# A change to a kernel

A Trainium2 kernel in Tile. Each change is traced through the code before it is run; then its result is given, and at the end why.

## The inputs

From the reference program:

~~~python
D_MODEL = 1024
BATCH = 1
SEQ = 1024
DEPTH = 1
GRID_W = 64
CTX_LEN = 256
D_MIX = D_MODEL
GLA_WIDTH = D_MIX // 2
POOL_WIDTH = D_MIX - GLA_WIDTH
GLA_HEADS = 4
GLA_DV = GLA_WIDTH // GLA_HEADS
GLA_DK = GLA_DV // 2
GLA_QK = GLA_HEADS * GLA_DK
GATE_RANK = 16
GATE_NORMALIZER = 16.0
GLA_CHUNK = 64
POOL_GROUPS = 4
POOL_GC = POOL_WIDTH // POOL_GROUPS
POOL_WINDOWS = (2, 4, 8, 16)
N_EXPERTS = 32
TOP_K = 4
D_FF = D_MODEL
SWIGLU_LIMIT = 7.0
SWIGLU_ALPHA = 1.702
EXPERT_BLOCK = 128
N_MOD = 6
EPS = 1e-6
D_IN = 2 * GLA_QK + 2 * GLA_WIDTH + 2 * GATE_RANK + POOL_WIDTH
SPLIT_POINTS = (GLA_QK, 2 * GLA_QK, 2 * GLA_QK + GLA_WIDTH, 2 * GLA_QK + 2 * GLA_WIDTH,
                2 * GLA_QK + 2 * GLA_WIDTH + GATE_RANK, 2 * GLA_QK + 2 * GLA_WIDTH + 2 * GATE_RANK)
kernel_name = "hybrid_gla_pool_moe_diffusion_layer"
_drawn_inputs = setup_inputs
def setup_inputs(seed: int = 0) -> dict:
    key = jax.random.key(seed)
    ks = jax.random.split(key, 32)
    nrm = lambda k, shp, s: jax.random.normal(k, shp, jnp.float32) * s
    L, D, E = DEPTH, D_MODEL, N_EXPERTS
    return {
        "x": nrm(ks[0], (BATCH, SEQ, D), 1.0),
        "c": nrm(ks[1], (BATCH, D), 1.0),
        "ctx": nrm(ks[2], (BATCH, CTX_LEN, D), 1.0),
        "c_ctx": nrm(ks[3], (D,), 1.0),
        "w_ada": nrm(ks[4], (L, D, N_MOD * D), 0.5 * D ** -0.5),
        "b_ada": nrm(ks[5], (L, N_MOD * D), 0.02),
        "norm_mix_w": 1.0 + nrm(ks[6], (L, D), 0.02),
        "norm_mlp_w": 1.0 + nrm(ks[7], (L, D), 0.02),
        "w_in": nrm(ks[8], (L, D, D_IN), D ** -0.5),
        "w_gk_f": nrm(ks[9], (L, GATE_RANK, GLA_QK), GATE_RANK ** -0.5),
        "b_gk_f": jax.random.uniform(ks[10], (L, GLA_QK), jnp.float32, -2.0, 4.0),
        "w_gk_b": nrm(ks[11], (L, GATE_RANK, GLA_QK), GATE_RANK ** -0.5),
        "b_gk_b": jax.random.uniform(ks[12], (L, GLA_QK), jnp.float32, -2.0, 4.0),
        "gla_norm_w": 1.0 + nrm(ks[13], (L, GLA_DV), 0.02),
        "w_pool": nrm(ks[14], (L, POOL_GROUPS, POOL_GC, POOL_GC), POOL_GC ** -0.5),
        "pool_scale": 1.0 + nrm(ks[15], (L, POOL_WIDTH), 0.1),
        "w_out": nrm(ks[16], (L, D_MIX, D), D_MIX ** -0.5),
        "w_router": nrm(ks[17], (L, D, E), D ** -0.5),
        "b_router": nrm(ks[18], (L, E), 0.01),
        "w_gu": nrm(ks[19], (L, E, D, 2 * D_FF), D ** -0.5),
        "b_gu": nrm(ks[20], (L, E, 2 * D_FF), 0.02),
        "w_down": nrm(ks[21], (L, E, D_FF, D), D_FF ** -0.5),
        "b_down": nrm(ks[22], (L, E, D), 0.02),
        "final_norm_w": 1.0 + nrm(ks[23], (D,), 0.02),
    }
def setup_inputs(seed=0):
    import zlib
    import numpy as np
    out = dict(_drawn_inputs(seed))
    spreads = {}
    factors = {'norm_mix_w': 4.972,
     'norm_mlp_w': 11.794,
     'gla_norm_w': 8.0,
     'b_router': 24.069,
     'b_gu': 23.692,
     'b_down': 64.0,
     'final_norm_w': 8.638,
     'pool_scale': 2.725}
    for name, (base, spread) in spreads.items():
        noise = np.random.default_rng([zlib.crc32(name.encode()), seed]).standard_normal(out[name].shape)
        drawn = base * np.exp(spread * noise) if base else spread * noise
        out[name] = __import__('jax').numpy.asarray(drawn.astype(out[name].dtype))
    for name, factor in factors.items():
        out[name] = (out[name] * factor).astype(out[name].dtype)
    return out
~~~

## The kernel

This version passes the check below. Parts that the changes do not touch are left out, as marked.

~~~python
from contextlib import ExitStack
import numpy as np
import concourse.bass as bass
import concourse.tile as tile
from concourse import mybir
from concourse._compat import with_exitstack
F32 = mybir.dt.float32
F32R = mybir.dt.float32r
BF16 = mybir.dt.bfloat16
I32 = mybir.dt.int32
U32 = mybir.dt.uint32
AF = mybir.ActivationFunctionType
ALU = mybir.AluOpType
PSUM = bass.MemoryType.PSUM
ET = mybir.EngineType
P = 128
D = 1024
KT = D // P
NTOK = 1024
NCTX = 256
NT = NTOK // P
GW = 64
NE = 32
# ... lines 24 to 26 left out
CAPR = 32
# ... lines 28 to 44 left out
def tile_hybrid_layer(ctx: ExitStack, tc: tile.TileContext, x, c, ctx_in, c_ctx, w_ada, b_ada, norm_mix_w,
# ... lines 46 to 54 left out
    V, S, G = nc.vector, nc.scalar, nc.gpsimd
# ... lines 56 to 60 left out
        def matmul(self, *a, **k):
            i = nc.tensor.matmul(*a, **k)
            if self.strict:
                tc.keep_in_program_order(i)
# ... lines 65 to 68 left out
    T = InOrder()
    def ld(dst, src):
        tc.keep_in_program_order(nc.sync.dma_start(dst, src))
    def pool(name, **kw):
        return tc.tile_pool(name=name, bufs=kw.pop("bufs", 1), reuse_waits="tile", **kw)
# ... lines 74 to 83 left out
    MS = [mix[:, 2048 * i:2048 * i + 2048] for i in range(4)]
# ... lines 85 to 88 left out
    G.iota(ti, pattern=[[1, P]], base=0, channel_multiplier=-1)
# ... lines 90 to 92 left out
    V.tensor_scalar(ident, tms, 0.0, None, op0=ALU.is_equal)
    ones = cp.tile([P, P], F32, name="ones")
# ... lines 95 to 110 left out
        T.matmul(o, lh, rh, start=start, stop=False)
        T.matmul(o, lh, rl, start=False, stop=False)
        T.matmul(o, ll, rh, start=False, stop=stop)
# ... lines 114 to 144 left out
    tp = inp.enter_context(pool("tp", bufs=2))
# ... lines 146 to 156 left out
        per = 1024 // n
# ... lines 158 to 277 left out
    def later(n, fn):
        todo.append((tick[0] + n, fn))
# ... lines 280 to 305 left out
    V.tensor_tensor(cs_, cs_, cc, op=ALU.mult)
# ... lines 307 to 323 left out
        V.tensor_scalar(xt, xt, rs, None, op0=ALU.mult)
# ... lines 325 to 337 left out
    def ada0(q):
        pg = bank("w")
# ... lines 340 to 348 left out
        rows = tp.tile([P, 512], F32, name="rows", tag="full")
# ... lines 350 to 361 left out
        V.tensor_tensor(sc, sc, bc(0), op=ALU.mult)
        V.tensor_tensor(sh, m[:, :, 0:2], bc(8), op=ALU.add)
        V.tensor_tensor(sh, m[:, :, 64:66], sh, op=ALU.add)
    def ada_chunk(n):
# ... lines 366 to 374 left out
        if k == KT - 1:
            pg = bank("w")
            for j in range(4):
                T.matmul(pg[32 * j:32 * j + 32], ones[:, 0:32], a[:, 512 * j:512 * j + 512], start=True, stop=True)
            rows = tp.tile([P, 512], F32, name="rows", tag="full")
# ... lines 380 to 391 left out
    at = [kp.tile([P, 2, 2, P], F32, name=f"at{d}") for d in range(2)]
# ... lines 393 to 438 left out
        S.activation(gl, gl, AF.Exp, scale=-1.0)
        S.activation(gl, gl, AF.Ln, bias=1.0)
# ... lines 441 to 483 left out
    def s_state(j):
# ... lines 485 to 502 left out
        def f_sp(b):
            if lat:
                sps[b] = wk.tile([P, 2, P], F32, name="sp", tag=f"sp{b}", bufs=1)
                for p in range(2):
                    S.activation(sps[b][:, p], Sd[:, p], AF.Copy, scale=es[:, p, b:b + 1])
# ... lines 508 to 518 left out
    def s_out(j):
# ... lines 520 to 525 left out
        for p in range(2):
            for hh in range(2):
                T.matmul(pO[hh][:, p * P:(p + 1) * P], at[d][:, hh, p],
                         vv[:, t, (2 * p + hh) * P:(2 * p + hh + 1) * P],
                         start=(p == 0), stop=False, skip_group_check=True)
        for p in range(2):
            for hh, b in ((0, 0), (1, 1), (0, 1), (1, 0)):
                hs, bs = slice(64 * hh, 64 * hh + 64), slice(64 * b, 64 * b + 64)
                T.matmul(pO[hh][bs, p * P:(p + 1) * P], qt[hs, p, bs], sps[b][hs, p],
                         start=False, stop=(p == 1), skip_group_check=True)
        ov = o_tile(t).rearrange("p (a h v) -> p h a v", a=2, h=2)
        for hh in range(2):
            src = pO[hh][:, :256].rearrange("p (a v) -> p a v", a=2)
            if t not in seen:
                S.activation(ov[:, hh], src, AF.Copy)
# ... lines 541 to 547 left out
    def finish0(t):
# ... lines 549 to 554 left out
        G.tensor_tensor(rs, sq, nhalf[:, :4], op=ALU.pow)
        FN[t] = rs
    def finish1(t):
        rs = FN.pop(t)
        for h in range(4):
            hs = slice(h * P, (h + 1) * P)
# ... lines 561 to 588 left out
    def pool_points(pb):
        ca = pb.tile([P, RH, 80], F32, name="ca")
        ra = pb.tile([P, 31, GW], F32, name="ra")
        for gi in (3, 2, 1, 0):
# ... lines 593 to 596 left out
            G.memset(ra[:, 0:lo_], 0.0)
            if w > 2:
                G.memset(ra[:, lo_ + RH:wrr], 0.0)
                G.memset(ca[:, :, 0:lo_ - 1], 0.0)
            if w > 4:
                G.memset(ca[:, :, lo_ + GW:n], 0.0)
            dst = ca if w > 2 else ra[:, lo_:lo_ + RH]
            G.tensor_tensor(dst[:, :, lo_:lo_ + GW - 1], src[:, :, 0:GW - 1], src[:, :, 1:GW], op=ALU.add)
            G.tensor_copy(dst[:, :, lo_ - 1:lo_], src[:, :, 0:1])
            if w > 2:
                G.tensor_copy(dst[:, :, lo_ + GW - 1:lo_ + GW], src[:, :, GW - 1:GW])
            yield
            s = 2
            while s < w:
                n -= s
                dst = ra[:, lo_:lo_ + RH] if 2 * s == w else ca[:, :, :n]
                G.tensor_tensor(dst, ca[:, :, :n], ca[:, :, s:s + n], op=ALU.add)
# ... lines 614 to 626 left out
            V.tensor_tensor(poolT[:, gi], res, poolT[:, gi], op=ALU.subtract)
# ... lines 628 to 630 left out
    S.activation(wrh, wr, AF.Copy)
    V.tensor_tensor(wrl, wr, wrh.bitcast(F32), op=ALU.subtract)
    def hidden(rows, which):
        kdone = [0]
        def upto(n):
            while kdone[0] < min(KT, n):
                hidden_k(rows, which, kdone[0])
                kdone[0] += 1
        return upto
    def ev_q(tok):
        def ev(j, p):
            if j < 2:
                S.activation(qT[:, j, tok], p, AF.Copy, scale=0.125)
            else:
                V.tensor_copy(kT[:, j - 2, tok], p)
        return ev
    def ev_v(t0):
        return lambda j, p: S.activation(vr[:, t0 + j], p, AF.Copy)
    def ev_g(t0):
        def ev(j, p):
            sgm = tp.tile([P, 512], F32, name="sgm", tag="full")
# ... lines 652 to 655 left out
        return ev
    def ev_p(tok):
        return lambda j, p: V.tensor_copy(poolT[:, j, tok], p)
    tokA, tokB = slice(0, 512), slice(512, 1024)
# ... lines 660 to 667 left out
    for k in range(KT):
# ... lines 669 to 672 left out
        _, wh, wl = next_unit()
        fl = (k == 0, k == KT - 1)
        for j in range(2):
            cs = slice(j * P, (j + 1) * P)
            mm3(pk_[j][:, :NCTX], wh[:, 0, cs], wl[:, 0, cs], hi[:, k, :NCTX], lo[:, k, :NCTX], *fl)
        for j in range(2):
            cs = slice(j * P, (j + 1) * P)
            mm3(pv_[j], hi[:, k, cs], lo[:, k, cs], wh[:, 0, 256:], wl[:, 0, 256:], *fl)
    for j in range(2):
        V.tensor_copy(kcT[:, j], pk_[j][:, :NCTX])
        S.activation(vcr[:, j], pv_[j], AF.Copy)
    proj_r(NCTX, [(0, slice(0, 128), slice(512, 640)), (64, slice(128, 256), slice(512, 640))])
# ... lines 685 to 690 left out
    def mix_to(half, n):
        while mdone.setdefault(half, 0) < min(n, KT):
            s = mdone[half]
            pm = bank("t")
            if s < 4:
# ... lines 696 to 698 left out
                S.activation(hi[:, s], pm, AF.Copy)
                V.tensor_tensor(lo[:, s], pm, hi[:, s].bitcast(F32), op=ALU.subtract)
            else:
# ... lines 702 to 704 left out
                S.activation(hi[:, s], pm, AF.Copy, scale=wnc)
                V.scalar_tensor_tensor(lo[:, s], pm, wnc, hi[:, s].bitcast(F32), op0=ALU.mult, op1=ALU.subtract)
# ... lines 707 to 710 left out
    pb = inp.enter_context(pool("pb"))
    ppt = pool_points(pb)
    credit = [0.0]
    def weave(gen, m=0, ada=True):
        n = R1.pop(0) if R1 else 0
        for _ in gen:
# ... lines 717 to 720 left out
            for _ in range(m):
# ... lines 722 to 725 left out
    T.strict = True
# ... lines 727 to 729 left out
    proj_r(512, [(0, tokA, slice(0, 512))])
    weave(block("R", 512, 512, ev_v(0)))
    for i in range(4):
        ld(rowsB[i], xr[(4 + i) * P:(5 + i) * P, :])
# ... lines 734 to 737 left out
    proj_r(512, [(64, slice(0, 512), slice(0, 512))])
    written.add("qk")
    wpl = gp.tile([P, 4, P], F32, name="wpl", tag="wrp")
    ld(wpl, w_pool[0].rearrange("g c d -> c g d"))
    psb = tp.tile([P, 512], F32, name="psb", tag="full")
    ld(psb, pool_scale[0:1, :].broadcast_to([P, 512]))
    G.tensor_tensor(wpl, wpl, psb.rearrange("p (g d) -> p g d", g=4), op=ALU.mult)
    weave(block("R", 512, 512, ev_v(4)))
    written.add("v")
    for dst in (acc, h2d):
        for r0, n in ((NTOK, P), (NTOK + P, PAD - P)):
            ld(dst[r0:r0 + n].rearrange("r (a b) -> r a b", b=P), ones[:n, None, :].to_broadcast([n, D // P, P]))
# ... lines 750 to 754 left out
    for i, r in enumerate(rowsA):
        ld(r, xr[i * P:(i + 1) * P, :])
# ... lines 757 to 760 left out
    def pre_g(kd):
        hidA(kd + 4)
        if kd >= 4:
            for _ in ppt:
# ... lines 765 to 770 left out
    written.add("g")
    for _ in ppt:
        pass
    inp.close()
    rp = ctx.enter_context(pool("rp", side="right"))
# ... lines 776 to 782 stand in the diff
    itmp = tabT.rearrange("p h t -> p (h t)")[:, :CAP].bitcast(I32)
    G.iota(itmp, pattern=[[1, CAP]], base=0, channel_multiplier=0)
    V.tensor_copy(io, itmp)
    pcols = rp.tile([P, 2], F32, name="pcol")
    pcol = pcols[:, 0:1]
    tcol = rp.tile([P, 2, NT], F32, name="tcol")
    for i, w in enumerate((P, 4 * P)):
        for j, t in enumerate(SEQ):
            G.memset(tcol[:, i, j:j + 1], float(w * t))
    pci = rp.tile([P, 1], I32, name="pci")
    G.iota(pci, pattern=[[0, 1]], base=0, channel_multiplier=1)
    V.tensor_copy(pcol, pci)
    V.tensor_scalar(pcols[:, 1:2], pcol, 4.0, None, op0=ALU.mult)
    jcol = rp.tile([P, 1], F32, name="jcol")
    for j in range(4):
        V.memset(jcol[32 * j:32 * j + 32], float(j))
    emod = rp.tile([P, 1], F32, name="emod")
    V.scalar_tensor_tensor(emod, jcol, -32.0, pcol, op0=ALU.mult, op1=ALU.add)
    rsel = rp.tile([P, 2, 8], F32, name="rsel")
    rhot = rp.tile([P, 8], BF16, name="rhot")
    V.scalar_tensor_tensor(rsel[:, 0], io[:, 0:8], -4.0, emod.to_broadcast([P, 8]), op0=ALU.mult, op1=ALU.add)
    V.tensor_scalar(rsel[:, 1], rsel[:, 0], 0.0, None, op0=ALU.is_ge)
# ... lines 805 to 810 stand in the diff
    dcol = rp.tile([P, 3], F32, name="dcol")
    V.tensor_scalar(scol[:, 0:1], pcol, 4096.0, None, op0=ALU.add)
    V.tensor_scalar(dcol[:, 0:1], pcol, float(NTOK), None, op0=ALU.add)
    for g in range(2):
        V.tensor_scalar(scol[:, 1 + g:2 + g], emod, 4096.0 + CAP0 + CAPR * g, None, op0=ALU.add)
        V.tensor_scalar(dcol[:, 1 + g:2 + g], emod, float(NTOK + CAP0 + CAPR * g), 4.0, op0=ALU.add, op1=ALU.mult)
    lt = rp.tile([P, P], BF16, name="lt")
    V.tensor_scalar(lt, tms, 0.0, None, op0=ALU.is_gt)
    V.scalar_tensor_tensor(lt, ident, -4096.0, lt, op0=ALU.mult, op1=ALU.add)
    onb = rp.tile([P, P], BF16, name="onb")
    V.memset(onb, 1.0)
    mb = rp.tile([P, NT, NE], BF16, name="mb")
    pre = rp.tile([P, NT + 1, NE], BF16, name="pre")
    V.memset(pre[:, 0], 4096.0 / P)
    linc = rp.tile([NE, NE], F32, name="linc")
    V.tensor_scalar(linc, tms[:NE, :NE], 0.0, None, op0=ALU.is_ge)
    capc = rp.tile([NE, 1], F32, name="capc")
    capt = rp.tile([NE, 1], F32, name="capt")
    V.tensor_scalar(capc, pcol[:NE], float(NREM), float(CAPR), op0=ALU.is_lt, op1=ALU.mult)
    V.tensor_scalar(capt, pcol[:NE], 1.0, float(CAPR), op0=ALU.is_lt, op1=ALU.mult)
    V.tensor_tensor(capc, capc, capt, op=ALU.add)
# ... lines 832 to 848 stand in the diff
    ld(wrt, w_router[0].rearrange("(k p) e -> p k e", p=P))
    brt = bp.tile([P, NE], F32, name="brt")
    ld(brt, b_router[0:1, :].broadcast_to([P, NE]))
    m24 = bp.tile([24, P], F32, name="m24")
    for i, src in enumerate((modd[2:4, :], modd[4:6, :])):
        ld(m24[8 * i:8 * i + 8], src.rearrange("a (k p) -> (a k) p", p=P))
    ld(m24[16:24], norm_mlp_w[0].rearrange("(k p) -> k p", p=P))
    cbr = bp.tile([P, NE], F32, name="cbr")
    def router_consts():
# ... lines 858 to 864 left out
        for k in range(KT):
            T.matmul(pb_[:, :NE], m[:, k:k + 1].to_broadcast([P, P]), wrt[:, k], start=(k == 0), stop=(k == KT - 1))
        V.tensor_tensor(cbr, pb_[:, :NE], brt, op=ALU.add)
        V.tensor_tensor(wrt, wrt, a2[:, :, None].to_broadcast([P, KT, NE]), op=ALU.mult)
# ... lines 869 to 878 left out
    def ev_out(half, cb):
        last = half == 0 and cb == 1
        def then(f, *a):
            if last:
                f(*a)
            else:
                later(1, lambda: f(*a))
        cs = slice(512 * cb, 512 * cb + 512)
        def ev(j, p):
# ... lines 888 to 896 left out
        def part1(t, j):
# ... lines 898 to 902 left out
            S.activation(hT, pp, AF.Copy)
# ... lines 904 to 910 left out
        def part2(t, j):
# ... lines 912 to 917 left out
            else:
# ... lines 919 to 921 left out
                if half == 0:
                    later(0 if j < 3 else 98, lambda: put_h2(t, j > 1))
        return ev
    def route(t):
# ... lines 926 to 933 left out
        V.tensor_tensor(eq, io[:, None, :NE].to_broadcast([P, TOPK, NE]),
                        ixf[:, :, None].to_broadcast([P, TOPK, NE]), op=ALU.is_equal)
        with nc.allow_low_precision(reason="zeros and ones, at most one of them set"):
            V.tensor_reduce(mb[:, i], eq.rearrange("p r e -> p e r"), axis=mybir.AxisListType.X, op=ALU.add)
        V.tensor_tensor(pre[:, i + 1], pre[:, i], mb[:, i], op=ALU.add)
        later(1 if t in OT[1] else 99, lambda: weights(i, m8, eq))
    def weights(i, m8, eq):
        ex = h2b["pool"].tile([P, TOPK], F32, name="ex", tag="ex", bufs=2)
        V.tensor_scalar(ex, m8[:, 0:TOPK], m8[:, 0:1], None, op0=ALU.subtract)
        sm = h2b["pool"].tile([P, 1], F32, name="sm", tag="sm", bufs=2)
        S.activation(ex, ex, AF.Exp, accum_out=sm)
        V.reciprocal(sm, sm)
        V.tensor_scalar(ex, ex, sm, None, op0=ALU.mult)
        V.tensor_tensor(eq, eq, ex[:, :, None].to_broadcast([P, TOPK, NE]), op=ALU.mult)
# ... lines 948 to 956 left out
    def put_h2(t, by_pool=False):
        u = h2b["pool"].tile([P, D], F32, name="h2", tag="h2", bufs=2)
        if by_pool:
            S.activation(u, h_rows(t), AF.Copy, scale=rsq[:, t:t + 1])
        for cs in (slice(0, 512), slice(512, 1024)):
            if by_pool:
                G.tensor_tensor(u[:, cs], u[:, cs], h2b["a2"][:, cs], op=ALU.mult)
                G.tensor_tensor(u[:, cs], u[:, cs], h2b["sh"][:, cs], op=ALU.add)
# ... lines 965 to 984 left out
    later(3, router_consts)
    weave(block("R", 512, 512, ev_out(1, 0), pre_mix(1), 4))
    for _ in gpt:
        pass
    T.strict = False
# ... lines 990 to 996 left out
    ld(nwb, norm_mlp_w[0:1, :].broadcast_to([P, D]))
    for dst, r in ((h2b["sh"], 2), (h2b["a2"], 4)):
        ld(dst, modd[r:r + 2, :].rearrange("a n -> (a n)")[None, :].broadcast_to([P, D]))
    V.scalar_tensor_tensor(h2b["a2"], h2b["a2"], 1.0, nwb, op0=ALU.add, op1=ALU.mult)
# ... lines 1001 to 1007 stand in the diff
    flush(50)
    with tc.high_priority():
        positions(1)
    flush()
# ... lines 1012 to 1015 left out
    rp = ctx.enter_context(pool("rp2", side="right"))
    g2b = rp.tile([P, D], F32, name="g2b")
    nc.scalar.dma_start(g2b, modd[6:8, :].rearrange("a n -> (a n)")[None, :].broadcast_to([P, D]))
    posm = rp.tile([P, NT, NE], F32, name="posm")
# ... lines 1020 to 1026 stand in the diff
    ixl = rp.tile([P, 1], I32, name="ixl")
    ms = ctx.enter_context(ExitStack())
    mps = ms.enter_context(ExitStack())
    pgu = mps.enter_context(pool("pgu", space=PSUM))
    pdn = mps.enter_context(pool("pdn", space=PSUM))
    prm = mps.enter_context(pool("prm", space=PSUM))
    ptr = mps.enter_context(pool("ptr", space=PSUM))
    tp = ms.enter_context(pool("tp3"))
    with tc.high_priority():
# ... lines 1036 to 1040 left out
        crow = tp.tile([P, NE + 1], F32, name="crow")
        V.tensor_copy(crow, pc[:, 0:NE + 1])
        cnt = crow[:, NE:NE + 1]
        rk = tp.tile([P, 2, NE], F32, name="rk")
        V.tensor_scalar(rk[:, 0], crow[:, 0:NE], cnt, None, op0=ALU.is_gt)
        V.scalar_tensor_tensor(rk[:, 1], crow[:, 0:NE], cnt, ltm, op0=ALU.is_equal, op1=ALU.mult)
        rank = tp.tile([P, 1], F32, name="rank")
        V.tensor_reduce(rank, rk.rearrange("p a e -> p (a e)"), axis=mybir.AxisListType.X, op=ALU.add)
        eqr = tp.tile([P, NE], F32, name="eqr")
        V.tensor_scalar(eqr, io[:, 0:NE], rank, None, op0=ALU.is_equal)
        pbd = tp.tile([P, 4, NE], F32, name="pbd")
        V.tensor_tensor(pbd, eqr[:, None, :].to_broadcast([P, 4, NE]),
                        jeq[:, :, None].to_broadcast([P, 4, NE]), op=ALU.mult)
        T.matmul(pe_[:, 0:NE], pcol[:NE].to_broadcast([NE, P]), eqr[:NE], start=True, stop=True)
        T.matmul(pe_[:, NE:2 * NE], cnt[:NE].to_broadcast([NE, P]), eqr[:NE], start=True, stop=True)
        V.tensor_copy(erow, pe_[0:1, 0:NE])
        py = prm.tile([P, 2, P], F32, name="py", tag="r")
        for h in range(2):
            T.matmul(py[:, h], tabT[:, h], pbd.rearrange("p j e -> p (j e)"), start=True, stop=True)
        V.tensor_copy(posm.rearrange("p t e -> p (t e)"), py.rearrange("p h r -> p (h r)"))
        for g in range(3):
            V.tensor_scalar(dfl[:, g], pe_[:, NE:2 * NE], scol[:, g:g + 1], dcol[:, g:g + 1],
# ... lines 1063 to 1070 stand in the diff
    def route_weights():
        flat = lg.rearrange("p t e -> p (t e)")
        S.activation(lgn, lg, AF.Copy)
        G.tensor_tensor(bdg, bdg, g2b[0:96], op=ALU.mult)
        px = ptr.tile([P, 2, P], F32, name="px", tag="t")
        for h in range(2):
            T.transpose(px[:, h], flat[:, h * P:(h + 1) * P], ident)
        wT = tp.tile([P, 2, P], F32, name="wT")
        S.activation(wT, px, AF.Copy)
        py = ptr.tile([P, 2, P], F32, name="pyw", tag="t")
        for h in range(2):
            T.matmul(py[:, h], wT[:, h], pbd.rearrange("p j e -> p (j e)"), start=True, stop=True)
        V.tensor_copy(flat, py.rearrange("p h r -> p (h r)"))
        eq = tp.tile([P, NT, NE], F32, name="eq")
        S.activation(info[:, :, :, 2], lg, AF.Copy)
        V.tensor_tensor(eq, lg, info[:, :, :, 2], op=ALU.subtract)
        S.activation(info[:, :, :, 3], eq, AF.Copy)
        V.tensor_tensor(eq, eq, info[:, :, :, 3], op=ALU.subtract)
        S.activation(info[:, :, :, 4], eq, AF.Copy)
        for j in range(4):
            S.activation(g2r[32 * j:32 * j + 32], g2b[32 * j:32 * j + 32, 256 * j:256 * j + 256], AF.Copy)
    def route_blocks():
        erb = tp.tile([NE, 2 * NE + 1], F32, name="erb")
        V.tensor_copy(erb[:, 0:NE], pe_[:NE, 0:NE])
        nb = tp.tile([NE, 1], F32, name="nb")
        tmp1 = tp.tile([NE, 1], F32, name="tmp1")
        over = tp.tile([NE, 1], F32, name="over")
        pcs = ptr.tile([NE, 8], F32, name="pcs", tag="t")
        T.matmul(pcs[:, 0:1], eqr[:NE], cnt[:NE], start=True, stop=True)
        V.tensor_tensor(over, pcs[:, 0:1], cap4, op=ALU.subtract)
# ... lines 1101 to 1105 left out
        pb = ptr.tile([P, 3, NE], F32, name="pblk", tag="t")
        nbb = tp.tile([NE, 2, MAXBLK], F32, name="nbb")
        V.tensor_copy(nbb[:, 0], nb.to_broadcast([NE, MAXBLK]))
        V.tensor_copy(nbb[:, 1], capc.to_broadcast([NE, MAXBLK]))
        T.matmul(pb[:MAXBLK, 0], nbb[:, 0], linc, start=True, stop=True)
        T.matmul(pb[:MAXBLK, 1], nbb[:, 0], ident[:NE, :NE], start=True, stop=True)
        T.matmul(pb[:MAXBLK, 2], nbb[:, 1], ident[:NE, :NE], start=True, stop=True)
        inc = tp.tile([MAXBLK, 3, NE], F32, name="inc")
        V.tensor_copy(inc, pb[:MAXBLK])
        V.tensor_copy(nblk1[:, 0:1], inc[0:1, 0, NE - 1:NE])
        V.tensor_scalar(nblk1[:, 1:2], inc[0:1, 0, NE - 1:NE], 1.0, None, op0=ALU.min)
        le = tp.tile([MAXBLK, NE], F32, name="le")
        V.tensor_scalar(le, inc[:, 0], pcol[:MAXBLK], None, op0=ALU.is_le)
        rb_ = tp.tile([MAXBLK, 1], F32, name="rb_")
        V.tensor_reduce(rb_, le, axis=mybir.AxisListType.X, op=ALU.add)
        V.tensor_tensor(le, le, inc[:, 1], op=ALU.mult)
        first = tp.tile([MAXBLK, 1], F32, name="first")
        V.tensor_reduce(first, le, axis=mybir.AxisListType.X, op=ALU.add)
        row = tp.tile([MAXBLK, 136], F32, name="row")
        V.memset(row, 0.0)
        V.tensor_scalar(row[:, 0:NE], io[:MAXBLK, 0:NE], rb_, None, op0=ALU.is_equal)
        capb = tp.tile([MAXBLK, 1], F32, name="capb")
        V.tensor_tensor(le, row[:, 0:NE], inc[:, 2], op=ALU.mult)
        V.tensor_reduce(capb, le, axis=mybir.AxisListType.X, op=ALU.add)
        eb = tp.tile([MAXBLK, 1], F32, name="eb")
        V.tensor_tensor(le, row[:, 0:NE], erb[:, 0:NE], op=ALU.mult)
        V.tensor_reduce(eb, le, axis=mybir.AxisListType.X, op=ALU.add)
        for i in range(3):
            V.tensor_scalar(row[:, (i + 1) * NE:(i + 2) * NE], io[:MAXBLK, 0:NE], eb, None, op0=ALU.is_equal)
        V.tensor_tensor(first, pcol[:MAXBLK], first, op=ALU.subtract)
        V.scalar_tensor_tensor(row[:, 4 * NE:4 * NE + 1], first, float(P), capb, op0=ALU.mult, op1=ALU.add)
        ebi = tp.tile([MAXBLK, 1], I32, name="ebi")
# ... lines 1138 to 1143 left out
    xp = ms.enter_context(pool("xp2", bufs=2))
    ap = ms.enter_context(pool("ap"))
    acc4 = acc.rearrange("t (j n) -> (t j) n", j=4)
    h2d4 = h2d.rearrange("t (j n) -> (t j) n", j=4)
# ... lines 1148 to 1163 stand in the diff
        nslot[0] += 1
        return slots[nslot[0] % 8]
    heavy, light = list(range(NREM)), list(range(NREM, NE))
    order = []
    for ch in dbg.get("ORD") or "HHHLLH" + "LH" * 12 + "LL":
        order.append(heavy.pop(0) if ch == "H" else light.pop() if len(order) < 2 else light.pop(0))
    assert sorted(order) == list(range(NE))
    nrem = [2 if r == 0 else 1 if r < NREM else 0 for r in order]
    R = {}
    def prep_sel(i, parts=None):
        r = order[i]
        sel = xp.tile([P, NT, CAP], BF16, name="sel", tag="sel")
        for cs in parts or [slice(0, CAP0 + CAPR * nrem[i])]:
            w = cs.stop - cs.start
            s_ = V.tensor_tensor(sel[:, :, cs], io[:, None, cs].to_broadcast([P, NT, w]),
                                 posm[:, :, r:r + 1].to_broadcast([P, NT, w]), op=ALU.is_equal)
            if parts:
                tc.keep_in_program_order(s_)
        R["sel", i] = sel
    def route_main(i, pq, main):
        r, sel = order[i], R["sel", i]
        for t in range(NT):
            T.matmul(pq[:, 0, main], sel[:, t, 0:P], info[:, t, r, main], start=(t == 0), stop=(t == NT - 1))
    def route_rem(i, pq, rem):
        r, sel = order[i], R["sel", i]
        for g in range(nrem[i]):
            for t in range(NT):
                for j in range(4):
                    T.matmul(pq[32 * j:32 * j + 32, 1 + g, rem], sel[:, t, P + CAPR * g:P + CAPR * (g + 1)],
                             info[:, t, r, rem], start=(t == 0), stop=(t == NT - 1))
    def gather_main(i, pq):
        r = order[i]
        ix = xp.tile([P, 1], I32, name="ix", tag="ix", bufs=4)
        s_ = V.scalar_tensor_tensor(ix, pq[:, 0, 0:1], pq[:, 0, 1:2], dfl[:, 0, r:r + 1], op0=ALU.add, op1=ALU.add)
        if i == 0:
            tc.keep_in_program_order(s_)
        xg = xp.tile([P, D], F32, name="xg2", tag="xg2", bufs=1)
        nc.gpsimd.indirect_dma_start(out=xg, out_offset=None, in_=h2d,
                                     in_offset=bass.IndirectOffsetOnAxis(ap=ix[:, 0:1], axis=0))
        R["ix", i], R["xg", i] = ix, xg
    def gather_rem(i, pq):
        r = order[i]
        R["ixr", i], R["xq", i] = [], []
        for g in range(nrem[i]):
# ... lines 1208 to 1211 left out
            nc.gpsimd.indirect_dma_start(out=xr_, out_offset=None, in_=h2d4,
                                         in_offset=bass.IndirectOffsetOnAxis(ap=ir[:, 0:1], axis=0))
# ... lines 1214 to 1220 left out
    def prep_route(i):
        pq = ptr.tile([P, 3, 8], F32, name="pq", tag="t")
        route_main(i, pq, slice(0, 5))
        route_rem(i, pq, slice(2, 7))
# ... lines 1225 to 1227 left out
    def transpose_split(src, q, dst):
        pp = ptr.tile([P, 4, P], F32, name="pps", tag="t")
# ... lines 1230 to 1232 left out
        part = slice(4 * q, 4 * q + 4)
        S.activation(dst[:, 0, part], pp, AF.Copy)
        V.tensor_tensor(dst[:, 1, part], pp, dst[:, 0, part].bitcast(F32), op=ALU.subtract)
    def transpose_rem(src, dst):
        pp = ptr.tile([P, 2, P], F32, name="ppr", tag="t")
        for i in range(2):
            T.transpose(pp[:, i], src[:, i * P:(i + 1) * P], ident)
        S.activation(dst, pp, AF.Copy)
# ... lines 1241 to 1269 left out
    RAW, HL, EV = {}, {}, {}
    AHEAD_LOAD, AHEAD_SPLIT = 5, 2
    pos_load, pos_split = [0], [0]
    def load_to(n):
        while pos_load[0] < min(n, len(stream)):
            kind, e, k = stream[pos_load[0]]
            s = wslot()
            if e not in EV:
                EV[e] = nc.values_load(erow[0:1, order[e]:order[e] + 1], engines=[ET.SP], min_val=0, max_val=NE - 1)
            ev = bass.ds(EV[e], 1)
            if kind == "gu":
                nc.sync.dma_start(s, w_gu[ev, k * P:(k + 1) * P, :].rearrange("e p n -> (e p) n"))
            else:
                nc.sync.dma_start(s.rearrange("p (k n) -> p k n", n=D),
                                  w_down[ev, k * P:(k + 2) * P, :].rearrange("e (k p) n -> p (e k) n", p=P))
            RAW[kind, e, k] = s
            pos_load[0] += 1
    def split_to(n):
        while pos_split[0] < min(n, len(stream)):
            key = stream[pos_split[0]]
            hl = hlp.tile([P, 2, 2048], F32R, name="hl", tag="hl")
            if pos_split[0] == 0:
                for u in range(2):
                    cs = slice(1024 * u, 1024 * u + 1024)
                    split(hl[:, :, cs], RAW[key][:, cs])
            else:
                split(hl, RAW[key])
# ... lines 1297 to 1304 stand in the diff
        if nrem[e]:
            rs.append(prm.tile([P, 512], F32, name="pR", tag="r"))
        if nrem[e] > 1:
            rs.append(pdn.tile([P, 2, 512], F32, name="pR1", tag="d")[:, 0])
        GU[e] = (g, rs)
    def gu_bias(e):
        g, rs = GU[e]
        q, j = divmod(order[e], 8)
        for n in range(4):
            rows = slice(32 * n, 32 * n + 32)
            T.matmul(g[:, n], rhot[rows, j:j + 1].to_broadcast([32, P]), bq[rows, q], start=False, stop=False)
    def gu_chunk(e, k):
# ... lines 1317 to 1320 left out
            mm3(g[:, n], xT[:, 0, k], xT[:, 1, k], hl[:, 0, n * 512:n * 512 + 512],
                hl[:, 1, n * 512:n * 512 + 512], k == 0, k == KT - 1)
        if k == (3 if rs else 1):
            gu_bias(e)
# ... lines 1325 to 1340 stand in the diff
        V.tensor_scalar(g, gate, 7.0, None, op0=ALU.min)
        S.activation(g, g, AF.Gelu_apprx_sigmoid)
        V.tensor_scalar(t, up, 1.0, -6.0, op0=ALU.add, op1=ALU.max)
        V.scalar_tensor_tensor(t, t, 8.0, g, op0=ALU.min, op1=ALU.mult)
# ... lines 1345 to 1358 left out
    def dn_chunk(e, k0):
# ... lines 1360 to 1370 left out
        for g, (r, aq) in enumerate(zip(rs, R["aqT", e])):
            for k in range(KT):
                for j in range(4):
                    T.matmul(r[32 * j:32 * j + 32], aq[:, k % 2, 32 * (k // 2):32 * (k // 2) + 32],
                             raws[k // 2][:, k % 2, 256 * j:256 * j + 256],
                             start=(g == 0 and k == 0), stop=(k == KT - 1), skip_group_check=True)
    def finish_e(e):
# ... lines 1378 to 1380 left out
        if e == NE - 1:
            for n in range(2):
                cs = slice(512 * n, 512 * n + 512)
# ... lines 1384 to 1391 left out
        nc.gpsimd.indirect_dma_start(out=acc, out_offset=bass.IndirectOffsetOnAxis(ap=ix[:, 0:1], axis=0),
                                     in_=y, in_offset=None, compute_op=ALU.add)
        for g, r in enumerate(rs):
            yq = ap.tile([P, 256], F32, name="yq", tag="yq", bufs=2)
            V.scalar_tensor_tensor(yq, r, wc[:, 1 + g:2 + g], g2r, op0=ALU.mult, op1=ALU.mult)
            nc.gpsimd.indirect_dma_start(out=acc4, out_offset=bass.IndirectOffsetOnAxis(ap=ixr[g][:, 0:1], axis=0),
                                         in_=yq, in_offset=None, compute_op=ALU.add)
    F = {}
# ... lines 1400 to 1405 left out
    def final_tables():
        F["y"] = ap.tile([P, 2, D], F32R, name="yhl", tag="aT")
        F["to"] = xp.tile([P, D], F32R, name="to", tag="xg2", bufs=1)
        row = ap.tile([P, D], F32, name="trow", tag="agm")
        G.iota(row.bitcast(I32), pattern=[[1, D]], base=0, channel_multiplier=0)
# ... lines 1411 to 1414 left out
        F["fw"] = ap.tile([P, D], F32, name="fw", tag="bq")
        nc.sync.dma_start(F["fw"], final_norm_w[None, :].broadcast_to([P, D]))
        st = F["st"] = xp.tile([P, 2, D], F32R, name="wb", tag="xT")
        S.activation(st[0:96, 1], bdg, AF.Copy)
        G.tensor_tensor(st[32:64, 1], bdg[32:64], st[32:64, 1].bitcast(F32), op=ALU.subtract)
        w3 = ap.tile([P, NT, 3, NE], F32, name="w3", tag="y")
        S.activation(w3, lgn[:, :, None, :].to_broadcast([P, NT, 3, NE]), AF.Copy)
        F["w3"] = w3
    def final_weights(h):
        pw = ptr.tile([P, 4, P], F32, name="pw3", tag="t")
# ... lines 1425 to 1427 left out
        S.activation(dst[0:96], pw[0:96], AF.Copy)
        V.tensor_tensor(dst[64:96], pw[64:96], dst[64:96].bitcast(F32), op=ALU.subtract)
    def final_out():
# ... lines 1431 to 1434 left out
        rs = [xp.tile([P, 1], F32, name="fr", tag="fr", bufs=NT) for _ in range(NT)]
        F["pb"] = {}
        def biases(t):
            i = SEQ.index(t)
            pb = pfp.tile([P, 2, 512], F32, name="pF", tag="f", bufs=4)
            for n in range(2):
                T.matmul(pb[:, n], F["st"][0:96, 0, i * P:(i + 1) * P], F["st"][0:96, 1, 512 * n:512 * n + 512],
                         start=True, stop=False)
            F["pb"][t] = pb
        def share(t):
            pb, h = F["pb"][t], F["h"][t]
            for n in range(2):
                for u in range(2):
                    T.matmul(pb[:, n], to[:, t * P:(t + 1) * P], yh[:, u, 512 * n:512 * n + 512],
                             start=False, stop=(u == 1))
            tc.keep_in_program_order(V.tensor_tensor(h, pb.rearrange("p a n -> p (a n)"), h, op=ALU.add))
# ... lines 1451 to 1453 left out
            G.tensor_scalar(ss, ss, EPS, None, op0=ALU.add)
            G.tensor_tensor(rs[t], ss, nhalf[:, 0:1], op=ALU.pow)
        def scaled(t):
            h = F["h"][t]
            if t in FP:
                S.activation(h, h, AF.Copy, scale=rs[t])
                G.tensor_tensor(h, h, fw, op=ALU.mult)
# ... lines 1461 to 1463 left out
        T.strict = True
# ... lines 1465 to 1481 left out
    with tc.high_priority():
        for i in range(2):
            if i == 0:
                prep_sel(0, (slice(0, P), slice(P, P + CAPR * nrem[0])))
            pq = ptr.tile([P, 3, 8], F32, name="pq", tag="t")
            route_main(i, pq, slice(0, 2))
            gather_main(i, pq)
            if i == 0:
                prep_sel(1, (slice(0, CAP0 + CAPR * nrem[1]),))
            pq = pdn.tile([P, 3, 8], F32, name="pqr", tag="d")
            route_rem(i, pq, slice(5, 7))
            gather_rem(i, pq)
            if i == 0:
                load_to(1)
                tc.keep_in_program_order(G.memset(slots[(nslot[0] + 1) % 8][0:1, 0:1], 0.0))
# ... lines 1497 to 1506 left out
    for i in range(2):
        pq = ptr.tile([P, 3, 8], F32, name="pq", tag="t")
        route_main(i, pq, slice(2, 5))
        route_rem(i, pq, slice(2, 5))
        slot_weights(i, pq)
    T.strict = True
# ... lines 1513 to 1547 left out
    T.strict = False
    ms.close()
    with ExitStack() as st:
# ... lines 1551 to 1554 left out
        ptr = st.enter_context(tc.tile_pool(name="ptr2", bufs=1, space=PSUM, reuse_waits="tile"))
        again = nc.values_load(nblk1[0:1, 1:2], min_val=0, max_val=1)
        with tc.For_i(0, again, 1):
            nc.gpsimd.indirect_dma_start(out=acc, out_offset=bass.IndirectOffsetOnAxis(ap=ixl[:, 0:1], axis=0),
                                         in_=slots[0][:, 0:D], in_offset=None, compute_op=ALU.add)
            eall = op.tile([1, MAXBLK], I32, name="eall")
            nc.sync.dma_start(eall, ove.rearrange("b o -> o b"))
            nblk = nc.values_load(nblk1[0:1, 0:1], min_val=0, max_val=MAXBLK - 1)
            with tc.For_i(0, nblk, 1) as ib:
# ... lines 1564 to 1569 stand in the diff
                    nc.sync.dma_start(s, w_gu[bass.ds(ev, 1), k * P:(k + 1) * P, :].rearrange("e p n -> (e p) n"))
                    wg.append(s)
                ohb = orow[:, None, 0:NE].to_broadcast([P, NT, NE])
                tt = op.tile([P, NT, NE], F32, name="tt")
# ... lines 1574 to 1576 left out
                V.tensor_scalar(pe, pe, orow[:, 4 * NE:4 * NE + 1], None, op0=ALU.subtract)
# ... lines 1578 to 1585 left out
                V.tensor_tensor(sel, io[:, None, 0:P].to_broadcast([P, NT, P]),
                                pe[:, :, None].to_broadcast([P, NT, P]), op=ALU.is_equal)
                pq = ptr.tile([P, 8], F32, name="opq", tag="t")
# ... lines 1589 to 1599 left out
                nc.gpsimd.indirect_dma_start(out=xg, out_offset=None, in_=h2d,
                                             in_offset=bass.IndirectOffsetOnAxis(ap=ix[:, 0:1], axis=0))
                def transp(src, name):
                    dst = op.tile([P, KT, P], F32, name=name)
                    for qq in range(2):
                        pp = ptr.tile([P, 4, P], F32, name="opp", tag="t")
                        for i in range(4):
                            k = 4 * qq + i
                            T.transpose(pp[:, i], src[:, k * P:(k + 1) * P], ident)
# ... lines 1609 to 1622 stand in the diff
                for k in range(0, KT, 2):
                    s = ow.tile([P, 2, D], F32, name="owd", tag="ow")
                    nc.sync.dma_start(s, w_down[bass.ds(ev, 1), k * P:(k + 2) * P, :]
                                      .rearrange("e (k p) n -> p (e k) n", p=P))
# ... lines 1627 to 1629 left out
                s_ = op.tile([P, D], F32, name="os_")
                V.tensor_scalar(g, pg[:, 0:2].rearrange("p a n -> p (a n)"), 7.0, None, op0=ALU.min)
                S.activation(s_, g, AF.Gelu_apprx_sigmoid)
                V.tensor_scalar(t_, pg[:, 2:4].rearrange("p a n -> p (a n)"), 1.0, -6.0, op0=ALU.add, op1=ALU.max)
                V.scalar_tensor_tensor(t_, t_, 8.0, s_, op0=ALU.min, op1=ALU.mult)
# ... lines 1635 to 1641 left out
                nc.gpsimd.indirect_dma_start(out=acc, out_offset=bass.IndirectOffsetOnAxis(ap=ix[:, 0:1], axis=0),
# ... lines 1643 to 1645 left out
            for t in range(NT):
                rs_ = slice(t * P, (t + 1) * P)
                h = op.tile([P, D], F32, name="oh", tag="oh", bufs=2)
                nc.sync.dma_start(h, acc[rs_, :])
                pw = ptr.tile([P, P], F32, name="opw", tag="t")
                T.transpose(pw[:NE], lgn[:, SEQ.index(t)], ident)
                wt = op.tile([NE, P], F32, name="owt", tag="owt")
                S.activation(wt, pw[:NE], AF.Copy)
# ... lines 1654 to 1664 left out
_INS = ['x', 'c', 'ctx', 'c_ctx', 'w_ada', 'b_ada', 'norm_mix_w', 'norm_mlp_w', 'w_in', 'w_gk_f', 'b_gk_f',
        'w_gk_b', 'b_gk_b', 'gla_norm_w', 'w_pool', 'pool_scale', 'w_out', 'w_router', 'b_router', 'w_gu',
        'b_gu', 'w_down', 'b_down', 'final_norm_w']
# ... lines 1668 to 1686 left out
~~~

## The check

Each version is built for the chip and then run in the instruction-level simulator with its race detector on. The run must end, and the outputs must be finite and agree with the reference within bounds. A version can fail by a data race, a semaphore race, a deadlock, NaN or inf, wrong values, a read of memory that it has not written, or a refusal by the build. The simulator fills memory that was never written with NaN and refuses most reads of bytes that still belong to an earlier tile. Tile gives a tile its slot at its first write; tiles of one tag take their slots in the order in which the code first writes them, while other ready work may be reordered; a deadlock over slots is found when the kernel is built. The race detector takes semaphore waits and drains, with what follows from them, as order. Queue order serves between TensorE's matmuls and transposes, except in the row-tile case below; on another engine it does not order a compute instruction's write after an earlier compute instruction's read, whatever the distance. It also counts as data races, when nothing orders them, two engines on one PSUM bank and 32-partition quadrant, reads included; two matmuls from different row tiles of one tiling mode into one bank and quadrant; and two Pool instructions in which different Q7 cores both read or both write the same 16 partitions, the cores being counted from each operand's start partition. A wait on an engine's compute instruction covers its earlier compute instructions. Most reads of SBUF or PSUM bytes last written under another tensor's name are refused, padding included.

## Change 1, to the kernel above

~~~diff
--- before.py
+++ after.py
@@ -776,7 +776,7 @@
     outp = ExitStack()
     bp = outp.enter_context(pool("bp", side="right"))
     lg = rp.tile([P, NT, NE], F32, name="lg")
-    ball = MS[1][:, 0:D].bitcast(BF16)
+    bt = MS[1][:, 0:768].bitcast(BF16).rearrange("p (i n) -> p i n", i=3)
     bdg = MS[1][0:96, D:2 * D]
     io = rp.tile([P, CAP], F32, name="io")
     tabT = rp.tile([P, 2, P], F32, name="tabT")
@@ -805,6 +805,8 @@
     V.scalar_tensor_tensor(rhot, rsel[:, 0], 4.0, rsel[:, 1], op0=ALU.is_lt, op1=ALU.mult)
     jeq = rp.tile([P, 4], F32, name="jeq")
     V.tensor_scalar(jeq, io[:, 0:4], jcol, None, op0=ALU.is_equal)
+    rquart = rp.tile([P, 4, 8], BF16, name="rquart")
+    V.tensor_tensor(rquart, rhot[:, None, :].to_broadcast([P, 4, 8]), jeq[:, :, None].to_broadcast([P, 4, 8]), op=ALU.mult)
     ltm = rp.tile([P, NE], F32, name="ltm")
     V.tensor_scalar(ltm, io[:, 0:NE], emod, None, op0=ALU.is_lt)
     scol = rp.tile([P, 3], F32, name="scol")
@@ -832,17 +834,16 @@
     V.tensor_scalar(capc, capc, float(CAP0), None, op0=ALU.add)
     cap4 = rp.tile([NE, 1], F32, name="cap4")
     V.tensor_scalar(cap4, capc, 4096.0, None, op0=ALU.add)
-    def build_ball():
-        V.memset(ball, 0.0)
-        b1 = MS[0]
+    def build_bt():
+        b1 = MS[0][:, 0:512]
+        for n in range(4):
+            ld(b1[32 * n:32 * n + 32], b_gu[0][:, 512 * n:512 * n + 512])
         for i in range(3):
-            ld(b1[32 * i:32 * i + 32], b_gu[0])
             ld(bdg[32 * i:32 * i + 32], b_down[0])
-        S.activation(ball[0:96], b1[0:96], AF.Copy)
-        for q, n in ((slice(32, 64), 1), (slice(64, 96), 2)):
-            for _ in range(n):
-                G.tensor_tensor(b1[q], b1[q], ball[q], op=ALU.subtract)
-                S.activation(ball[q], b1[q], AF.Copy)
+        for i in range(3):
+            S.activation(bt[:, i], b1, AF.Copy)
+            if i < 2:
+                V.tensor_tensor(b1, b1, bt[:, i], op=ALU.subtract)
     g1b = bp.tile([P, D], F32, name="g1b")
     ld(g1b, modd[0:2, :].rearrange("a n -> (a n)")[None, :].broadcast_to([P, D]))
     wrt = bp.tile([P, KT, NE], F32, name="wrt")
@@ -1001,7 +1002,7 @@
     weave(block("R", 512, 512, ev_out(1, 1), pre_next, 4))
     for i, t in enumerate(OT[1]):
         later(2 + 3 * i, lambda t=t: put_h2(t))
-    later(3, build_ball)
+    later(3, build_bt)
     weave(block("R", 512, 512, ev_out(0, 0), pre_mix(0), 4))
     positions(0)
     weave(last_block(ev_out(0, 1)))
@@ -1020,7 +1021,6 @@
     lgn = rp.tile([P, NT, NE], F32, name="lgn")
     info = rp.tile([P, NT, NE, 7], BF16, name="info")
     g2r = rp.tile([P, 256], F32, name="g2r")
-    ohp = rp.tile([P, NE], BF16, name="ohp")
     dfl = rp.tile([P, 3, NE], F32, name="dfl")
     nblk1 = rp.tile([1, 2], I32, name="nblk1")
     erow = rp.tile([1, NE], I32, name="erow")
@@ -1063,8 +1063,6 @@
                             op0=ALU.is_le, op1=ALU.mult)
             if g:
                 V.tensor_scalar(dfl[:, g], dfl[:, g], jcol, None, op0=ALU.add)
-    V.tensor_copy(ohp, eqr)
-    V.memset(ohp[96:128], 0.0)
     for i, v in enumerate((0, 5)):
         S.activation(info[:, :, :, v], tcol[:, i, :, None].to_broadcast([P, NT, NE]), AF.Copy)
         S.activation(info[:, :, :, v + 1], pcols[:, i:i + 1, None].to_broadcast([P, NT, NE]), AF.Copy)
@@ -1148,16 +1146,15 @@
     nslot = [0]
     bq = ap.tile([P, 4, 512], BF16, name="bq", tag="bq")
     def bias_rows():
-        perm = tp.tile([P, NE, 4], BF16, name="perm")
+        perm = ap.tile([P, 2 * D], BF16, name="perm", tag="y")[:, 0:1536].rearrange(
+            "p (a q n j i) -> p a q n j i", a=3, q=4, n=4, j=8)
         V.memset(perm, 0.0)
         for i in range(3):
-            V.tensor_copy(perm[32 * i:32 * i + 32, :, i], eqr[32 * i:32 * i + 32])
-        flat = perm.rearrange("p r i -> p (r i)")
+            V.tensor_copy(perm[:, i, :, :, :, i], pbd.rearrange("p n (q j) -> p q n j", q=4))
         for q in range(4):
             pb = ptr.tile([P, 512], F32, name="pbq", tag="t")
-            for n in range(4):
-                T.matmul(pb[32 * n:32 * n + 32], flat[0:96, 32 * q:32 * q + 32], ball[0:96, n * 512:n * 512 + 512],
-                         start=True, stop=True)
+            for i in range(3):
+                T.matmul(pb, perm[:, i, q].rearrange("p n j i -> p (n j i)"), bt[:, i], start=(i == 0), stop=(i == 2))
             S.activation(bq[:, q], pb, AF.Copy)
     slots = RS + [MS[0], MS[2], MS[3]] + RX
     def wslot():
@@ -1297,8 +1294,6 @@
             HL[key] = hl
             pos_split[0] += 1
     GU, DN = {}, {}
-    def onehot(i, n):
-        return ohp[:, order[i]:order[i] + 1].to_broadcast([P, n])
     def gu_start(e):
         g = pgu.tile([P, 4, 512], F32, name="pG", tag="g")
         rs = []
@@ -1325,16 +1320,19 @@
         if k % 4 < 3:
             return
         raws = [(q, RAW.pop(("gu", e, q)).rearrange("p (h n) -> p h n", h=2)) for q in range(k - 3, k + 1)]
-        bf = ball[:, 0:2048].rearrange("p (h n) -> p h n", h=2)
         for r, xq in zip(rs, R["xqT", e]):
-            if k == 3:
-                for j in range(4):
-                    T.matmul(r[32 * j:32 * j + 32], onehot(e, CAPR), bf[:, :, 256 * j:256 * j + 256],
-                             start=True, stop=False)
             for q, raw in raws:
                 for j in range(4):
                     T.matmul(r[32 * j:32 * j + 32], xq[:, q % 2, 32 * (q // 2):32 * (q // 2) + 32],
-                             raw[:, :, 256 * j:256 * j + 256], start=False, stop=(q == KT - 1))
+                             raw[:, :, 256 * j:256 * j + 256], start=(q == 0), stop=(q == KT - 1))
+                if q:
+                    continue
+                s_, jj = divmod(order[e], 8)
+                for h in range(2):
+                    for j in range(4):
+                        T.matmul(r[32 * j:32 * j + 32, 256 * h:256 * h + 256],
+                                 rquart[:, 2 * h + j // 2, jj:jj + 1].to_broadcast([P, CAPR]),
+                                 bq[:, s_, 256 * (j % 2):256 * (j % 2) + 256], start=False, stop=False)
     def act_unit(gate, up, w, tag, bufs):
         g = ap.tile([P, w], F32, name="ag", tag="ag" + tag)
         t = ap.tile([P, w], F32, name="at", tag="at" + tag, bufs=bufs)
@@ -1564,6 +1562,8 @@
                 ev = nc.values_load(eall[0:1, bass.ds(ib, 1)], engines=[ET.SP], min_val=0, max_val=NE - 1)
                 orow = op.tile([P, 136], F32, name="orow")
                 nc.sync.dma_start(orow, ovt[bass.ds(ib, 1), :].broadcast_to([P, 136]))
+                brow = op.tile([1, 2048], F32, name="brow")
+                nc.sync.dma_start(brow, b_gu[0][bass.ds(ev, 1), :])
                 wg, wd = [], []
                 for k in range(KT):
                     s = ow.tile([P, 2048], F32, name="owg", tag="ow")
@@ -1609,14 +1609,9 @@
                         S.activation(dst[:, 4 * qq:4 * qq + 4], pp, AF.Copy)
                     return dst
                 xT = transp(xg, "oxT")
-                po_ = ptr.tile([P, 8], F32, name="opo", tag="t")
-                T.matmul(po_[:3 * NE, 0:1], orow[0:1, NE:4 * NE], ones[0:1, 0:1], start=True, stop=True)
-                ohl = op.tile([P, P], BF16, name="ohl")
-                V.memset(ohl, 0.0)
-                V.tensor_copy(ohl[0:96], po_[0:96, 0:1].to_broadcast([96, P]))
                 pg = pgu.tile([P, 4, 512], F32, name="opg")
                 for n in range(4):
-                    T.matmul(pg[:, n], ohl, ball[:, n * 512:n * 512 + 512], start=True, stop=False)
+                    T.matmul(pg[:, n], ones[0:1, 0:P], brow[:, n * 512:n * 512 + 512], start=True, stop=False)
                 for k in range(KT):
                     for n in range(4):
                         T.matmul(pg[:, n], xT[:, k], wg[k][:, n * 512:n * 512 + 512], start=False, stop=(k == KT - 1))
~~~

### Trace

1. The hunks in order.
- 776: `ball` ([P, 2048] bf16 over `MS[1][:, 0:D]`) becomes `bt`, [P, 3, 512] bf16 over `MS[1][:, 0:768]`. `bdg` stays at columns 1024 to 2047.
- 805: new `rquart` [P, 4, 8] bf16, the product of `rhot` and `jeq`.
- 832, 1001: `build_bt` loads `b_gu` into `b1 = MS[0][:, 0:512]`, column block n on quadrant n, and splits it into three bf16 terms `bt[:, i]`. The subtraction moves from GpSimd to VectorE.
- 1020, 1063, 1297: `ohp` and `onehot` go.
- 1148: `perm` moves from `tp` to `ap`, tag "y", 4096 bytes a partition; three accumulating matmuls per q into `pb`, tag "t".
- 1325: the remainder banks `r` get `start=(q == 0)`, and the bias comes from `rquart` and `bq` after q = 0.
- 1564, 1609: the overflow loop loads `brow` [1, 2048] fp32 and seeds `pg` with `ones[0:1, 0:P]`; `po_` and `ohl` go.

2. `build_bt`. `b_gu[0]` is [32, 2048], so each load is [32, 512]: `b1[32n + e, c] = b_gu[e, 512n + c]`, all 128 partitions written. `bt[:, 0]` is bf16(b1), then `b1 -= bt[:, 0]`, `bt[:, 1]`, `b1 -= bt[:, 1]`, `bt[:, 2]`. 768 fp32 columns are 1536 bf16, which is 3 × 512, all written before any read, so the dropped memset leaves no gap. Both VectorE inputs start at partition 0. Columns 0 to 767 stop short of `bdg` at 1024.

3. `rquart`. `rhot[p, j]` is 1 where 0 ≤ emod − 4j < 4, with emod = p mod 32; `jeq[p, n]` is 1 where p // 32 = n. So `rquart[p, n, j]` is 1 on partitions 32n + 4j to 32n + 4j + 3. Both inputs are written on the lines just above it.

4. The content of `perm`. `pbd[p, n, r] = eqr[p, r] · jeq[p, n]`. For this to select an expert on all four quadrants, `eqr[p]` must describe expert p mod 32; `ltm` is built from `emod`, and the old code read `eqr[32i:32i+32]` as the same table for i = 0, 1, 2. The fourth quadrant comes from `pc`, whose lines are left out; `py` already contracts `pbd` over all 128 partitions. The axes give 3 · 4 · 4 · 8 · i = 1536, so i = 4. After the memset, `perm[p, a, q, n, j, a] = pbd[p, n, 8q + j]`, and index 3 of the last axis stays 0. The copy has three free dims of 4, 4 and 8 on both sides, with steps 128, 32, 4 on the output. Elements 1536 to 2047 of the tile are never written and no printed line reads them.

5. The matmuls into `pb`. `perm[:, i, q]` flattens to 128 contiguous columns, m = 32n + 4j + i'. Trip i contributes only on rows with i' = i: the sum over p = 32n' + e of `pbd[p, n, 8q + j] · bt[p, i, c]` picks n' = n and the expert of rank 8q + j, giving term i of `b_gu[e, 512n + c]`. For q = 1, row 45 is n = 1, j = 3, i' = 1: term 1 of the rank-11 expert, columns 512 to 1023. The old code put `flat` column 32q + 4j + i on row 32n + 4j + i with `ball` columns 512n onward, which is the same layout, so `gu_bias` finds what it expects. `start=(i == 0)` clears the bank on all four quadrants, then two trips add. Both operands are bf16, and each value is one bf16 number plus zeros, so the copy into `bq` is exact.

6. Can tag "y" block? `perm` is written by the memset and last read by the twelfth matmul of `bias_rows`. Those matmuls need `bt`, `pbd` and the tag "t" slot, none of which depends on a "y" tile. The call of `bias_rows` and the allocation of `y` are left out. `gu_bias` of the first expert reads `bq`, so the call precedes the first `finish_e` and `final_tables`; `perm` is first in write order and is released before `y` is needed. As for size, `w3` under the same tag is 8 · 3 · 32 · 4 = 3072 bytes, and `y`, scattered as rows of `acc` of D columns, is 4096 bytes if fp32, equal to `perm`. `tp3` loses 256 bytes, `rp2` loses 64, `rp` gains 64.

7. The remainder bank, indices. `r` is [P, 512]; quadrant j holds `raw[:, h, 256j:256j + 256]` at columns 256h, that is gate-up column 1024h + 256j + c. This lies in block n = 2h + j // 2 at offset 256 · (j % 2) + c, which matches `rquart[:, 2 * h + j // 2, jj]` and `bq[:, s_, 256 * (j % 2):...]`. For h = 1, j = 3, rank 5: n = 3, s_ = 0, jj = 5, partitions 116 to 119 are summed, three terms and a zero row, columns 1792 to 2047. The old `bf[:, 1, 768:1024]` named the same columns.

8. The remainder bank, written-bits. At k = 3, q runs 0 to 3. For q = 0 four matmuls with `start=True` each write one quadrant over 512 columns. The Trainium skill, page "PSUM — Partial Sum Buffer", states that a first matmul clears the bits of the bank only on the quadrants it writes, so j = 1 leaves j = 0 intact. The eight bias matmuls follow with `start=False` on set bits and add; q = 1 to 3 add. At k = 7, q runs 4 to 7: `start` is false throughout, `if q: continue` skips the bias, and `stop` comes at q = 7. The bias enters once per bank. With `nrem` 2, the second `r` is another bank and gets its own start. The second half-width matmul has no start flag, so the page's warning about two groups in one quadrant does not apply.

9. Row tiles. The bias matmuls contract over all 128 partitions, as the neighbouring `xq` matmuls do, and differ only in column tile, so queue order on TensorE serves. `bq` is read by `gu_bias` earlier in the same chunk at k = 3, hence already written. Its slot passes to `fw` only in `final_tables`; the added reads extend its life no further than the last `gu_chunk`, which also calls `gu_bias`.

10. The overflow loop. `ev` is loaded for SP and the new DMA issues from `nc.sync`. `b_gu[0][ds(ev, 1), :]` is [1, 2048] with `ev` bounded to 0..31. The `w_gu` line indexes without `[0]`, which suggests a re-view on lines left out; the printed uses of `b_gu[0]` treat it as [32, 2048]. The seed matmul has fp32 operands, both on partition 0, K = 1, N = 512, one bank per n, with `start=True`. The 128-row matmuls that follow use a different tiling mode, so the row-tile rule of the check is not met. `brow` reserves 8192 bytes on every partition, less 256 for `ohl`. `ms.close()` has freed the expert pools by then, but the pools `op` and `ow` are declared on lines left out, and the total cannot be formed.

11. Weighing. No printed line gives a race, an unwritten read or a wrong index; the layout of `bq` is unchanged and the bias columns match. The riskiest new access is the half-width accumulation into `r`, closed by `start=(q == 0)` on the four preceding matmuls. The open points are the 8 KiB of `brow` and the unprinted size and order of tag "y", either of which would show at build. The forecast is a pass.

Verdict before the run: it passes the check (chance of passing: 77 in 100).

### Result

The version passed the check.

## Why change 1 passed

A near version failed with a data race:

~~~text
PsumBankConflict: PSUM bank conflict (core 0): PE WRITE(pR_5076) and the earlier PE WRITE(pR_5076) both use PSUM bank 6, partitions 0-31, and nothing orders them: the earlier instruction is PE instruction #2774 and engine PE is only synchronized with PE instructions through #2728. PSUM collision: two Tensor Engine matmuls from different row tiles (stationary operands at SBUF partitions 0 and 64, tiling mode 32x32) write the same PSUM bank quadrant (partitions 0-31 and 0-31) without ordering. The PE array runs different row tiles of one tiling mode concurrently; on trn2 this is NRT error 1004 (PSUM_COLLISION) at 4 or more fp32 columns per matmul and silently wrong sums at 1-2 columns.
[cut]
~~~

From that version to this one:

~~~diff
--- before.py
+++ after.py
@@ -806,4 +806,6 @@
     jeq = rp.tile([P, 4], F32, name="jeq")
     V.tensor_scalar(jeq, io[:, 0:4], jcol, None, op0=ALU.is_equal)
+    rquart = rp.tile([P, 4, 8], BF16, name="rquart")
+    V.tensor_tensor(rquart, rhot[:, None, :].to_broadcast([P, 4, 8]), jeq[:, :, None].to_broadcast([P, 4, 8]), op=ALU.mult)
     ltm = rp.tile([P, NE], F32, name="ltm")
     V.tensor_scalar(ltm, io[:, 0:NE], emod, None, op0=ALU.is_lt)
@@ -1320,17 +1322,16 @@
         raws = [(q, RAW.pop(("gu", e, q)).rearrange("p (h n) -> p h n", h=2)) for q in range(k - 3, k + 1)]
         for r, xq in zip(rs, R["xqT", e]):
-            if k == 3:
+            for q, raw in raws:
+                for j in range(4):
+                    T.matmul(r[32 * j:32 * j + 32], xq[:, q % 2, 32 * (q // 2):32 * (q // 2) + 32],
+                             raw[:, :, 256 * j:256 * j + 256], start=(q == 0), stop=(q == KT - 1))
+                if q:
+                    continue
                 s_, jj = divmod(order[e], 8)
                 for h in range(2):
                     for j in range(4):
-                        rows = slice(64 * h + 32 * (j // 2), 64 * h + 32 * (j // 2) + 32)
                         T.matmul(r[32 * j:32 * j + 32, 256 * h:256 * h + 256],
-                                 rhot[rows, jj:jj + 1].to_broadcast([32, CAPR]),
-                                 bq[rows, s_, 256 * (j % 2):256 * (j % 2) + 256],
-                                 start=(h == 0), stop=False, skip_group_check=True)
-            for q, raw in raws:
-                for j in range(4):
-                    T.matmul(r[32 * j:32 * j + 32], xq[:, q % 2, 32 * (q // 2):32 * (q // 2) + 32],
-                             raw[:, :, 256 * j:256 * j + 256], start=False, stop=(q == KT - 1))
+                                 rquart[:, 2 * h + j // 2, jj:jj + 1].to_broadcast([P, CAPR]),
+                                 bq[:, s_, 256 * (j % 2):256 * (j % 2) + 256], start=False, stop=False)
     def act_unit(gate, up, w, tag, bufs):
         g = ap.tile([P, w], F32, name="ag", tag="ag" + tag)
~~~

The weakest place is the bias added into the remainder bank `r`. Quadrant j is written twice, once per h, from block n = 2h + j // 2 of `bq`. The near version picked that block by slicing `rows`, so each matmul had 32 rows and 32 columns. For j = 0 the operands began at partition 0 (h = 0) and partition 64 (h = 1), both writing partitions 0-31 of `pR`. That matches the message: row tiles 0 and 64, tiling mode 32x32, one quadrant of bank 6.

The rule stands in the message and in the Trainium skill, page "PSUM — Partial Sum Buffer": different row tiles of one tiling mode may not write one bank and quadrant at once, and software must order them. The two agree.

This version selects by mask: `rquart[:, 2 * h + j // 2, jj:jj + 1]` and `bq[:, s_, ...]` span all 128 partitions, so there is one row tile and queue order serves. `start=(q == 0)` then opens each quadrant over all 512 columns before the bias adds.

`gu_bias` still slices `rhot[rows, ...]`; there each row tile writes its own bank, `g[:, n]`. The chip was not run.

The trace in hindsight. The forecast was right. Step 9 decided it: "The bias matmuls contract over all 128 partitions", which removes the row-tile collision that failed the near version. Step 11 ranked the written-bits of the half-width accumulation as the riskiest point; the near run puts the risk on row tiles. Step 4 rested on the left-out lines of `pc`, step 6 on the left-out call of `bias_rows` and the allocation of `y`, step 10 on the left-out declarations of the pools `op` and `ow` and on a guess about `w_gu`. The pass settles the space for `brow` and the slot order of tag "y". It does not show that the overflow loop took a trip.

To carry over. When small matmuls are added into a shared PSUM bank, list for each bank and quadrant the start partitions of the stationary operands. Two row tiles of one tiling mode need separate banks or quadrants, or ordering; a 128-partition masked operand keeps them in one row tile.
